# A change to a kernel

A Trainium2 kernel in Tile for eight cores. Each change is traced through the code before it is run; then its result is given, and at the end why.

## The inputs

From the reference program:

~~~python
D_MODEL = 2048
BATCH = 1
SEQ = 512
DEPTH = 1
BRANCH_W = D_MODEL // 2
HEAD_DIM = 128
N_HEADS_A = BRANCH_W // HEAD_DIM
DH_A = HEAD_DIM // 2
DV_A = HEAD_DIM
N_HEADS_B = BRANCH_W // HEAD_DIM
N_KV_B = N_HEADS_B // 4
GROUP_B = N_HEADS_B // N_KV_B
DH_B = HEAD_DIM
ROPE_THETA = 10000.0
GRID_W = 64
Q_BLOCK = 128
EPS = 1e-6
COL_SIZES = (
    N_HEADS_A * 2 * DH_A,
    N_HEADS_A * 2 * DH_A,
    N_HEADS_A * DV_A,
    BRANCH_W,
    N_HEADS_B * DH_B,
    N_KV_B * DH_B,
    N_KV_B * DH_B,
    BRANCH_W,
    D_MODEL,
    D_MODEL,
)
COL_TOTAL = int(sum(COL_SIZES))
SPLIT_POINTS = tuple(int(c) for c in np.cumsum(COL_SIZES)[:-1])
kernel_name = "hybrid_gated_diffattn_axialgqa_block"
_drawn_inputs = setup_float32
def setup_float32(seed: int = 0) -> dict:
    key = jax.random.key(0)
    ks = jax.random.split(key, 16)
    f32 = jnp.float32
    x = jax.random.normal(ks[0], (BATCH, SEQ, D_MODEL), f32)
    norm_g = 1.0 + 0.01 * jax.random.normal(ks[1], (DEPTH, D_MODEL), f32)
    w_in = jax.random.normal(ks[2], (DEPTH, D_MODEL, COL_TOTAL), f32) * D_MODEL ** -0.5
    lambda_q1 = 0.1 * jax.random.normal(ks[3], (DEPTH, DH_A), f32)
    lambda_k1 = 0.1 * jax.random.normal(ks[4], (DEPTH, DH_A), f32)
    lambda_q2 = 0.1 * jax.random.normal(ks[5], (DEPTH, DH_A), f32)
    lambda_k2 = 0.1 * jax.random.normal(ks[6], (DEPTH, DH_A), f32)
    subln_g = 1.0 + 0.01 * jax.random.normal(ks[7], (DEPTH, DV_A), f32)
    q_norm_g = 1.0 + 0.01 * jax.random.normal(ks[8], (DEPTH, DH_B), f32)
    k_norm_g = 1.0 + 0.01 * jax.random.normal(ks[9], (DEPTH, DH_B), f32)
    w_out_a = jax.random.normal(ks[10], (DEPTH, BRANCH_W, D_MODEL), f32) * BRANCH_W ** -0.5
    w_out_b = jax.random.normal(ks[11], (DEPTH, BRANCH_W, D_MODEL), f32) * BRANCH_W ** -0.5
    w_o = jax.random.normal(ks[12], (DEPTH, D_MODEL, D_MODEL), f32) * D_MODEL ** -0.5
    final_g = 1.0 + 0.01 * jax.random.normal(ks[13], (D_MODEL,), f32)
    return {"x": x, "norm_g": norm_g, "w_in": w_in,
            "lambda_q1": lambda_q1, "lambda_k1": lambda_k1,
            "lambda_q2": lambda_q2, "lambda_k2": lambda_k2,
            "subln_g": subln_g, "q_norm_g": q_norm_g, "k_norm_g": k_norm_g,
            "w_out_a": w_out_a, "w_out_b": w_out_b, "w_o": w_o, "final_g": final_g}
def setup_float32(seed=0):
    import zlib
    import numpy as np
    out = dict(_drawn_inputs(seed))
    spreads = {}
    factors = {'norm_g': 8.0,
     'lambda_q1': 8.0,
     'lambda_k1': 5.961,
     'lambda_q2': 8.0,
     'lambda_k2': 2.728,
     'subln_g': 8.0,
     'q_norm_g': 8.0,
     'k_norm_g': 8.0,
     'final_g': 5.551}
    for name, (base, spread) in spreads.items():
        noise = np.random.default_rng([zlib.crc32(name.encode()), seed]).standard_normal(out[name].shape)
        drawn = base * np.exp(spread * noise) if base else spread * noise
        out[name] = __import__('jax').numpy.asarray(drawn.astype(out[name].dtype))
    for name, factor in factors.items():
        out[name] = (out[name] * factor).astype(out[name].dtype)
    return out
def setup_inputs():
    return {k: jnp.asarray(v).astype(jnp.bfloat16) for k, v in setup_float32(0).items()}
~~~

## The kernel

This version passes the check below.

~~~python
import numpy as np
from concourse import mybir
import concourse.bass as bass
from concourse.masks import make_identity
BF = mybir.dt.bfloat16
F16 = mybir.dt.float16
F32 = mybir.dt.float32
I32 = mybir.dt.int32
AF = mybir.ActivationFunctionType
OP = mybir.AluOpType
AX = mybir.AxisListType
EPS = 1e-6
GROUPS = [list(range(8))]
def input_shard_spec():
    return {}
def _tables():
    inv = 1.0 / (10000.0 ** (np.arange(0, 64, 2, dtype=np.float32) / np.float32(64)))
    s = np.arange(512, dtype=np.float32)
    angs = [s[:, None] * inv, np.floor(s / 64)[:, None] * inv, (s % 64)[:, None] * inv]
    cos = np.concatenate([np.concatenate([np.cos(a), np.cos(a)], 1) for a in angs], 1)
    sin = np.concatenate([np.concatenate([-np.sin(a), np.sin(a)], 1) for a in angs], 1)
    both = np.stack([cos, sin], 1).reshape(4, 128, 2, 192).transpose(1, 2, 0, 3)
    return np.ascontiguousarray(both.reshape(128, 2 * 4 * 192)).astype(np.float16)
def kernel(tc, ins, outs):
    nc = tc.nc
    x, w = ins["x"], ins["w_in"]
    tab = nc.inline_tensor(_tables(), name="ropetab")
    out = outs[0]
    pid_sp = nc.sync.partition_id()
    o128 = nc.sync.snap(pid_sp * 128)
    o64 = nc.sync.snap(pid_sp * 64)
    o256 = nc.sync.snap(pid_sp * 256)
    g2 = nc.vector.snap((nc.vector.partition_id() // 4) * 2)
    g2p = nc.gpsimd.snap((nc.gpsimd.partition_id() // 4) * 2)
    with (
        tc.sbuf_pool(name="sb", bufs=1) as sb,
        tc.psum_pool(name="ps", bufs=1) as ps,
        tc.manual_schedule(
            engines={mybir.EngineType.PE, mybir.EngineType.DVE, mybir.EngineType.Activation}
        ),
    ):
        def t(shape, dt, name, bufs=None, tag=None):
            kw = {}
            if bufs:
                kw = dict(bufs=bufs, tag=tag or name)
            return sb.tile(shape, dt, name=name, **kw)
        def acc(name, tag="f"):
            return ps.tile([128, 512], F32, name=name, tag=tag, bufs=2)
        def po(name, shape=(128, 512)):
            return ps.tile(list(shape), F32, name=name, tag="o", bufs=2)
        turn = [0]
        def bank(name):
            turn[0] += 1
            return ps.tile([128, 512], F32, name=name, tag=("tp", "kv")[turn[0] % 2], bufs=1)
        def rsqrt_steps(dst, src, n, scale, tagp):
            v = t([128, n], F32, tagp + "_v")
            h = t([128, n], F32, tagp + "_h")
            y = t([128, n], F32, tagp + "_y")
            q = t([128, n], F32, tagp + "_q")
            nc.vector.tensor_scalar(v[:], src, scale, EPS, op0=OP.mult, op1=OP.add)
            yield
            nc.vector.tensor_scalar(
                y[:].bitcast(I32), v[:].bitcast(I32), 1, None, op0=OP.logical_shift_right
            )
            nc.vector.tensor_scalar(h[:], v[:], -0.5, None, op0=OP.mult)
            yield
            nc.vector.tensor_scalar(
                y[:].bitcast(I32), y[:].bitcast(I32), -1.0, float(0x5F3759DF),
                op0=OP.mult, op1=OP.add,
            )
            for it in range(2):
                yield
                nc.vector.tensor_tensor(q[:], y[:], y[:], op=OP.mult)
                yield
                nc.vector.tensor_tensor(q[:], q[:], h[:], op=OP.mult)
                yield
                nc.vector.scalar_tensor_tensor(
                    dst if it == 1 else y[:], q[:], 1.5, y[:], op0=OP.add, op1=OP.mult
                )
        def rsqrt(*args):
            for _ in rsqrt_steps(*args):
                pass
        xt = t([128, 4, 2048], BF, "xt", bufs=1, tag="xm")
        gn16 = t([16, 128], BF, "gn16")
        w1 = t([128, 16, 4, 128], BF, "w1", bufs=1, tag="w1")
        wkv = t([128, 16, 64], BF, "wkv")
        wz = t([128, 16, 2, 128], BF, "wz", bufs=1, tag="wz")
        wg = t([128, 16, 2, 256], BF, "wg")
        woa = t([128, 8, 256], BF, "woa")
        wob = t([128, 8, 256], BF, "wob")
        wo = t([128, 16, 256], BF, "wo")
        rt = t([128, 2, 4, 192], F16, "rt", bufs=1, tag="rt")
        lam4 = t([128, 4, 64], BF, "lam4")
        gq = t([128, 128], BF, "gq")
        gk = t([128, 128], BF, "gk")
        gs = t([128, 128], BF, "gs")
        gf = t([128, 256], BF, "gf")
        xr = x[0].rearrange("(s p) d -> p s d", p=128)
        wr = w[0].rearrange("(k p) c -> p k c", p=128)
        def load_x(c):
            nc.sync.dma_start(
                out=xt[:, :, c * 256:(c + 1) * 256], in_=xr[:, :, c * 256:(c + 1) * 256]
            )
        def load_gate(j, base, kk, n):
            ks = slice(n * kk, n * kk + n)
            nc.sync.dma_start(out=wg[:, ks, j, :], in_=wr[:, ks, bass.ds(o256 + base, 256)])
        def load_w1(k, n):
            ks = slice(k, k + n)
            for j, base in enumerate((0, 1024, 4096, 2048)):
                nc.sync.dma_start(
                    out=w1[:, ks, j, :], in_=wr[:, ks, bass.ds(o128 + base, 128)]
                )
        load_x(0)
        nc.scalar.dma_start(out=gn16[:], in_=ins["norm_g"][0].rearrange("(k p) -> k p", p=128))
        load_x(1)
        for c in range(8):
            load_gate(0, 6656, c, 2)
            load_w1(2 * c, 2)
            if c % 2 == 0:
                ks = slice(2 * c, 2 * c + 4)
                nc.sync.dma_start(out=wkv[:, ks, :], in_=wr[:, ks, bass.ds(o64 + 5120, 64)])
            if c < 6:
                load_x(c + 2)
            if c == 4:
                nc.sync.dma_start(out=rt[:], in_=tab[:, :].rearrange("p (a s c) -> p a s c", a=2, s=4))
                for tl, n in ((gq, "q_norm_g"), (gk, "k_norm_g"), (gs, "subln_g")):
                    nc.sync.dma_start(out=tl[:], in_=ins[n][0].partition_broadcast(128))
        for j, n in enumerate(("lambda_q1", "lambda_k1", "lambda_q2", "lambda_k2")):
            nc.sync.dma_start(out=lam4[:, j, :], in_=ins[n][0].partition_broadcast(128))
        for kk in range(4):
            for j, base in enumerate((3072, 5632)):
                ks = slice(4 * kk, 4 * kk + 4)
                nc.sync.dma_start(
                    out=wz[:, ks, j, :], in_=wr[:, ks, bass.ds(o128 + base, 128)]
                )
        for kk in range(4):
            load_gate(1, 8704, kk, 4)
        for tl, n in ((woa, "w_out_a"), (wob, "w_out_b")):
            nc.sync.dma_start(
                out=tl[:],
                in_=ins[n][0].rearrange("(k p) c -> p k c", p=128)[:, :, bass.ds(o256, 256)],
            )
        for kk in range(2):
            ks = slice(8 * kk, 8 * kk + 8)
            nc.sync.dma_start(
                out=wo[:, ks, :],
                in_=ins["w_o"][0].rearrange("(k p) c -> p k c", p=128)[:, ks, bass.ds(o256, 256)],
            )
        xres = t([128, 4, 256], BF, "xres", bufs=1, tag="rt")
        nc.sync.dma_start(out=xres[:], in_=xr[:, :, bass.ds(o256, 256)])
        nc.sync.dma_start(
            out=gf[:], in_=ins["final_g"][bass.ds(o256, 256)].partition_broadcast(128)
        )
        idb = t([128, 128], BF, "idb")
        idh = t([128, 128], F16, "idh")
        onesh = t([128, 128], F16, "onesh")
        epst = t([128, 1], F32, "epst")
        nc.vector.memset(epst[:], EPS)
        warm = t([128, 512], BF, "warm", bufs=1, tag="junk")
        nc.vector.memset(warm[:], 0.0)
        wp = bank("wp")
        for i in range(8):
            nc.tensor.matmul(wp[:], warm[:, 0:128], warm[:], start=True, stop=True)
        make_identity(nc, idb[:])
        nc.vector.tensor_copy(idh[:], idb[:])
        nc.vector.memset(onesh[:], 1.0)
        xpb = [
            b[:].bitcast(BF).rearrange("p (h s c) -> p h s c", h=2, s=4)[:, 0]
            for b in (bank("xpb0"), po("xpb1"))
        ]
        nc.tensor.transpose(xpb[1][:, 0, 0:16], gn16[:], idb[0:16, 0:16])
        gT = t([128, 16], F32, "gT")
        nc.vector.tensor_copy(gT[:], xpb[1][:, 0, 0:16])
        xT = t([128, 16, 512], F16, "xT")
        qkv = [acc(f"qkv{s}", "sf"[s % 2]) for s in range(4)]
        kvp = bank("kvp")
        gpa = po("gpa")
        junk = t([128, 512], BF, "junk", bufs=1, tag="junk")
        ss = t([128, 4, 4], F32, "ss")
        def xpose(k):
            for s in range(4):
                nc.tensor.transpose(xpb[k % 2][:, s, :], xt[:, s, k * 128:(k + 1) * 128], idb[:])
            src = xpb[k % 2].rearrange("p a b -> p (a b)")
            nc.vector.tensor_scalar(xT[:, k, :], src, gT[:, k:k + 1], None, op0=OP.mult)
        def squares(h):
            for s in range(4):
                nc.scalar.activation(
                    junk[:], xt[:, s, h * 512:(h + 1) * 512], AF.Square, accum_out=ss[:, s, h:h + 1]
                )
        def proj_gate(k):
            nc.tensor.matmul(
                gpa[:], wg[:, k, 0, 0:128], xT[:, k, :], start=(k == 0), stop=(k == 15)
            )
        def proj_kv(k, s):
            nc.tensor.matmul(
                kvp[:, s * 64:(s + 1) * 64], xT[:, k, s * 128:(s + 1) * 128], wkv[:, k, :],
                start=(k == 0 and s == 0), stop=(k == 15), skip_group_check=True,
            )
        def proj(k, s):
            nc.tensor.matmul(
                qkv[s][:], xT[:, k, s * 128:(s + 1) * 128], w1[:, k].rearrange("p a b -> p (a b)"),
                start=(k == 0), stop=(k == 15),
            )
        TAIL = 12
        for h in range(4):
            squares(h)
        for k in range(4):
            xpose(k)
        done = 4
        for k in range(TAIL):
            proj_gate(k)
            for s in range(4):
                proj(k, s)
                if s == 1 and k == 10:
                    xpose(done)
                    done += 1
            for s in range(4):
                proj_kv(k, s)
            if done < 16:
                xpose(done)
                done += 1
        assert done == 16
        sst = t([128, 4], F32, "sst")
        nc.vector.reduce_sum(sst[:], ss[:], axis=AX.X)
        rstd = t([128, 4], F32, "rstd")
        rsqrt(rstd[:], sst[:], 4, 1.0 / 2048, "rx")
        hrstd = t([128, 4], F32, "hrstd")
        nc.vector.tensor_scalar(hrstd[:], rstd[:], 0.5, None, op0=OP.mult)
        dgr = t([128, 4, 128], F16, "dgr")
        for s in range(4):
            nc.vector.tensor_scalar(dgr[:, s, :], idh[:], rstd[:, s:s + 1], None, op0=OP.mult)
        lprod = t([128, 2, 64], F32, "lprod")
        nc.vector.tensor_tensor(lprod[:], lam4[:, 0::2, :], lam4[:, 1::2, :], op=OP.mult)
        lsum = t([128, 2], F32, "lsum")
        nc.vector.reduce_sum(lsum[:], lprod[:], axis=AX.X)
        lexp = t([128, 2], F32, "lexp")
        nc.scalar.activation(lexp[:], lsum[:], AF.Exp)
        nlam = t([128, 1], F32, "nlam")
        nc.vector.scalar_tensor_tensor(
            nlam[:], lexp[:, 1:2], -0.2, lexp[:, 0:1], op0=OP.add, op1=OP.subtract
        )
        tabf = t([128, 2, 4, 384], F16, "tabf")
        tabk = t([128, 2, 4, 128], F16, "tabk")
        def swapped(ap):
            return ap.rearrange("p (b h f) -> p b h f", h=2, f=32)[:, :, ::-1, :]
        def blocks(ap):
            return ap.rearrange("p (b h f) -> p b h f", h=2, f=32)
        gsw = t([128, 2, 128], BF, "gsw")
        for j, g in enumerate((gq, gk)):
            nc.gpsimd.tensor_copy(blocks(gsw[:, j, :]), swapped(g[:]))
        for a in range(2):
            nc.gpsimd.tensor_copy(
                tabf[:, a, :, 0:256].rearrange("p s (b c) -> p s b c", b=4),
                rt[:, a, :, 0:64].unsqueeze(2).to_broadcast([128, 4, 4, 64]),
            )
            for j, dst, g in ((0, tabf[:, a, :, 256:384], gq), (1, tabk[:, a], gk)):
                gg = g[:] if a == 0 else gsw[:, j, :]
                nc.gpsimd.tensor_tensor(
                    dst, rt[:, a, :, 64:192], gg.unsqueeze(1).to_broadcast([128, 4, 128]), op=OP.mult
                )
        kvm = t([128, 256], F16, "kvm")
        kvall = t([128, 8, 256], F16, "kvall")
        oallA = t([128, 8, 512], BF, "oallA")
        oallB = t([128, 8, 512], BF, "oallB")
        mallt = t([128, 2, 8, 512], BF, "mallt", bufs=1, tag="xm")
        mall = [mallt[:, h] for h in range(2)]
        fallt = t([128, 4, 8, 258], BF, "fallt")
        def send(cc, j, dst, src):
            inc = cc.remote_dma_broadcast_einops(
                dst, src, remote_sem=cc.sems[j], repeat="R p f -> S p R f"
            )
            cc.wait_inc(cc.sems[j], inc, acquire=[dst])
        X = t([128, 4, 512], F16, "X")
        R = t([128, 4, 384], F16, "R")
        qTA = t([128, 512], F16, "qTA")
        kTA = t([128, 512], F16, "kTA")
        kqTB = t([128, 2, 512], F16, "kqTB")
        kTB, qTB = kqTB[:, 0], kqTB[:, 1]
        ssqk = t([128, 8], F32, "ssqk")
        rqk = t([128, 8], F32, "rqk")
        scq = t([128, 4], F32, "scq")
        ZA = t([128, 4, 128], BF, "ZA")
        ZB = t([128, 4, 128], BF, "ZB")
        thg = t([128, 2, 2, 512], BF, "thg")
        rbc = t([128, 512], F16, "rbc")
        Rq = t([128, 4, 128], F16, "Rq")
        def rope(s):
            nc.scalar.activation(X[:, s, :], qkv[s][:], AF.Copy, scale=rstd[:, s:s + 1])
            t1 = t([128, 384], F16, "t1", bufs=2)
            t2 = t([128, 384], F16, "t2", bufs=2)
            nc.vector.tensor_tensor(t1[:], X[:, s, 0:384], tabf[:, 0, s, :], op=OP.mult)
            nc.vector.tensor_tensor(
                blocks(t2[:]), swapped(X[:, s, 0:384]), blocks(tabf[:, 1, s, :]), op=OP.mult
            )
            nc.vector.tensor_tensor(R[:, s, :], t1[:], t2[:], op=OP.add)
            jq = t([128, 128], F16, "jq", bufs=2)
            nc.scalar.activation(jq[:], X[:, s, 256:384], AF.Square, accum_out=ssqk[:, s:s + 1])
        def halves(b, dt=F16):
            return b[:].bitcast(dt).rearrange("p (h s c) -> p h s c", h=2, s=4)
        def rope_T(s):
            for j in range(2):
                nc.tensor.transpose(rT[j][:, s, :], R[:, s, j * 128:(j + 1) * 128], idh[:])
        def flat(ap):
            return ap.rearrange("p a b -> p (a b)")
        later = []
        def z_post(s, zp):
            th_z = t([128, 256], F32, "th_z", bufs=2)
            zs = t([128, 256], F32, "zs", bufs=2)
            za = t([128, 128], F32, "za", bufs=2)
            def one():
                nc.scalar.activation(th_z[:], zp[:, 0:256], AF.Tanh, scale=hrstd[:, s:s + 1])
            def two():
                nc.vector.scalar_tensor_tensor(
                    zs[:], th_z[:], 1.0, zp[:, 0:256], op0=OP.add, op1=OP.mult
                )
                nc.gpsimd.tensor_scalar(ZB[:, s, :], zs[:, 128:256], hrstd[:, s:s + 1], None, op0=OP.mult)
                nc.gpsimd.tensor_scalar(za[:], zs[:, 0:128], hrstd[:, s:s + 1], 0.8, op0=OP.mult, op1=OP.mult)
                nc.gpsimd.tensor_tensor(ZA[:, s, :], za[:], gs[:], op=OP.mult)
            later.append([one, two])
        def gate_act(b, c, src):
            gt = t([128, 512], F32, "gt", bufs=2)
            def one():
                nc.vector.tensor_tensor(gt[:], src, rbc[:], op=OP.mult)
            def two():
                nc.scalar.activation(thg[:, b, c, :], gt[:], AF.Tanh, scale=0.5)
            later.append([one, two])
        def run_later(n=1):
            for _ in range(n):
                for steps in list(later):
                    steps.pop(0)()
                    if not steps:
                        later.remove(steps)
        def filler():
            for s in range(4):
                zp = acc(f"zp{s}")
                for k in range(16):
                    nc.tensor.matmul(
                        zp[:, 0:256], xT[:, k, s * 128:(s + 1) * 128],
                        wz[:, k].rearrange("p a b -> p (a b)"), start=(k == 0), stop=(k == 15),
                    )
                    if k == 15:
                        z_post(s, zp)
                    yield 1
            for b, c in ((0, 1), (1, 0), (1, 1)):
                gp = acc(f"gp{b}{c}")
                for k in range(16):
                    nc.tensor.matmul(
                        gp[:], wg[:, k, b, c * 128:(c + 1) * 128], xT[:, k, :],
                        start=(k == 0), stop=(k == 15),
                    )
                    if k == 15:
                        gate_act(b, c, gp[:])
                    yield 2
        fillit = filler()
        filled = [0]
        def fill(n):
            while n > 0:
                step = next(fillit, None)
                if step is None:
                    return
                n -= step
                filled[0] += step
        denA = t([128, 4, 2], F32, "denA")
        denB = t([128, 4], F32, "denB")
        kr = t([128, 4, 128], F16, "kr")
        vB = t([128, 4, 128], F16, "vB")
        kn = t([128, 4, 128], F16, "kn")
        def a_score(q, h):
            sp = acc(f"sA{q}{h}", "s")
            nc.tensor.matmul(
                sp[:], qTA[64 * h:64 * h + 64, q * 128:(q + 1) * 128],
                kTA[64 * h:64 * h + 64, :], start=True, stop=True,
            )
            return sp
        def row_max(sp):
            nb = t([128, 1], F32, "nb", bufs=4)
            nc.vector.reduce_max(nb[:], sp[:], axis=AX.X, negate=True)
            return nb
        def expo(sp, nb, h, den):
            P = t([128, 512], BF, f"P{h}", bufs=2)
            nc.scalar.activation(P[:], sp[:], AF.Exp, bias=nb[:], accum_out=den)
            return P
        def a_T(q, P1, P2, dg):
            pt = bank(f"ptA{q}")
            for kb in range(4):
                ks = slice(kb * 128, (kb + 1) * 128)
                nc.tensor.matmul(pt[:, ks], P1[:, ks], dg[:, 0], start=True, stop=False)
                nc.tensor.matmul(pt[:, ks], P2[:, ks], dg[:, 1], start=False, stop=True)
            return pt
        def pv(o, q, PT, V):
            for kb in range(4):
                nc.tensor.matmul(
                    o[:, q * 128:(q + 1) * 128], PT[:, kb * 128:(kb + 1) * 128], V(kb),
                    start=(kb == 0), stop=(kb == 3),
                )
        def b_kv_steps():
            nc.vector.tensor_copy(
                kr[:].rearrange("p s (i c) -> p i s c", i=2),
                kvall[:, bass.ds(g2, 2), :].rearrange("p i (s c) -> p i s c", s=4),
            )
            k1 = t([128, 512], F16, "k1")
            k2 = t([128, 512], F16, "k2")
            krf = flat(kr[:])
            nc.gpsimd.tensor_tensor(k1[:], krf, flat(tabk[:, 0]), op=OP.mult)
            nc.gpsimd.tensor_tensor(blocks(k2[:]), swapped(krf), blocks(flat(tabk[:, 1])), op=OP.mult)
            nc.gpsimd.tensor_tensor(k1[:], k1[:], k2[:], op=OP.add)
            for s in range(4):
                jk = t([128, 128], F16, "jk", bufs=2)
                nc.scalar.activation(jk[:], kr[:, s, :], AF.Square, accum_out=ssqk[:, 4 + s:5 + s])
            yield
            yield from rsqrt_steps(rqk[:], ssqk[:], 8, 1.0 / 128, "rqk")
            yield
            nc.vector.tensor_scalar(scq[:], rqk[:, 0:4], 128.0 ** -0.5, None, op0=OP.mult)
            nc.gpsimd.tensor_tensor(
                kn[:], k1[:].rearrange("p (s c) -> p s c", s=4),
                rqk[:, 4:8].unsqueeze(2).to_broadcast([128, 4, 128]), op=OP.mult,
            )
            nc.gpsimd.tensor_tensor(
                Rq[:], R[:, :, 256:384], scq[:].unsqueeze(2).to_broadcast([128, 4, 128]), op=OP.mult
            )
            nc.gpsimd.tensor_copy(
                vB[:].rearrange("p s (i c) -> p i s c", i=2),
                kvall[:, bass.ds(g2p + 4, 2), :].rearrange("p i (s c) -> p i s c", s=4),
            )
        def b_qkT():
            pk = halves(bank("pk"))
            for j, src in enumerate((kn, Rq)):
                for s in range(4):
                    nc.tensor.transpose(pk[:, j, s, :], src[:, s, :], idh[:])
            nc.vector.tensor_copy(
                kqTB[:].rearrange("p a b -> p (a b)"), pk.rearrange("p j s c -> p (j s c)")
            )
        def b_score(q):
            sp = acc(f"sB{q}", "s")
            nc.tensor.matmul(sp[:], qTB[:, q * 128:(q + 1) * 128], kTB, start=True, stop=True)
            return sp
        def b_T(q, PB):
            pt = halves(bank(f"ptB{q}"), BF)[:, 0]
            for kb in range(4):
                nc.tensor.transpose(pt[:, kb, :], PB[:, kb * 128:(kb + 1) * 128], idb[:])
            PT = t([128, 512], BF, "PT", bufs=2)
            nc.vector.tensor_copy(PT[:], flat(pt))
            return PT
        ro = t([128, 4], F32, "ro")
        so = t([128, 4], F32, "so")
        def subln_steps():
            ri = t([128, 4], F32, "ri")
            sn = t([128, 4], F32, "sn")
            nc.vector.tensor_tensor(ri[:], denA[:, :, 0], denA[:, :, 1], op=OP.mult)
            yield
            nc.vector.reciprocal(ri[:], ri[:])
            yield
            nc.vector.tensor_tensor(sn[:], ri[:], ri[:], op=OP.mult)
            yield
            nc.vector.tensor_tensor(sn[:], sn[:], so[:], op=OP.mult)
            yield
            yield from rsqrt_steps(ro[:], sn[:], 4, 1.0 / 128, "ro")
            yield
            nc.vector.tensor_tensor(ro[:], ro[:], ri[:], op=OP.mult)
        def o_square(oA, q):
            jo = t([128, 128], BF, "jo", bufs=2)
            nc.scalar.activation(jo[:], oA[:, q * 128:(q + 1) * 128], AF.Square, accum_out=so[:, q:q + 1])
        def gate_o(og, q, o, sc, Z):
            nc.vector.scalar_tensor_tensor(
                og[:, q, :], o[:, q * 128:(q + 1) * 128], sc[:, q:q + 1], Z[:, q, :],
                op0=OP.mult, op1=OP.mult,
            )
        def gate_T(p, og, q):
            nc.tensor.transpose(p[:, q, :], og[:, q, :], idb[:])
        def step(it, n):
            for _ in range(n):
                next(it, None)
        with tc.collective(
            replica_groups=GROUPS,
            shared_outs=[kvall[:], oallA[:], oallB[:], mallt[:], fallt[:]], sems=9,
        ) as cc:
            for k in range(TAIL, 16):
                for s in range(4):
                    proj_kv(k, s)
            nc.vector.tensor_tensor(
                kvm[:].rearrange("p (s c) -> p s c", s=4),
                kvp[:, 0:256].rearrange("p (s c) -> p s c", s=4),
                rstd[:].unsqueeze(2).to_broadcast([128, 4, 64]), op=OP.mult,
            )
            send(cc, 0, kvall[:], kvm[:])
            rbp = bank("rbp")
            for s in range(4):
                for k in range(TAIL, 16):
                    proj(k, s)
                if s == 0:
                    for k in range(TAIL, 16):
                        proj_gate(k)
                    for i in range(4):
                        nc.tensor.matmul(
                            rbp[:, i * 128:(i + 1) * 128], onesh[:], dgr[:, i, :], start=True, stop=True
                        )
                    nc.scalar.copy(rbc[:], rbp[:])
                    rTb = halves(bank("rT"))
                    rT = [rTb[:, 0], rTb[:, 1]]
                rope(s)
                if s == 3:
                    rope_T(0)
            fill(3)
            rope_T(1)
            fill(5)
            rope_T(2)
            fill(5)
            rope_T(3)
            nc.scalar.copy(kTA[:], flat(rT[1]))
            nc.vector.tensor_scalar(qTA[:], flat(rT[0]), 0.125, None, op0=OP.mult)
            gate_act(0, 0, gpa[:])
            run_later()
            fill(5)
            sA = [a_score(0, 0), a_score(0, 1)]
            run_later()
            oA = po("oA")
            oB = po("oB")
            vA = lambda kb: X[:, kb, 384:512]
            vBf = lambda kb: vB[:, kb, :]
            nb = [row_max(sA[0]), row_max(sA[1])]
            bkv = b_kv_steps()
            P = [expo(sA[h], nb[h], h, denA[:, 0, h:h + 1]) for h in range(2)]
            fill(8)
            PTs = [None] * 4
            FA, FA2, FB = 6, 3, 4
            for q in range(4):
                nxt = [a_score(q + 1, 0)] if q < 3 else [b_score(0)]
                fill(FA)
                nbn = [row_max(nxt[0])]
                dg = t([128, 2, 128], BF, "dg", bufs=2)
                nc.vector.tensor_scalar(
                    dg[:, 1], idb[:], denA[:, q, 0:1], nlam[:], op0=OP.mult, op1=OP.mult
                )
                nc.vector.tensor_scalar(dg[:, 0], idb[:], denA[:, q, 1:2], None, op0=OP.mult)
                nxt.append(a_score(q + 1, 1) if q < 3 else b_score(1))
                fill(FA2)
                if q > 0:
                    pv(oA, q - 1, PTs[q - 1], vA)
                pt = a_T(q, P[0], P[1], dg)
                nbn.append(row_max(nxt[1]))
                if q < 3:
                    P = [expo(nxt[h], nbn[h], h, denA[:, q + 1, h:h + 1]) for h in range(2)]
                else:
                    P = [expo(nxt[h], nbn[h], 0, denB[:, h:h + 1]) for h in range(2)]
                PTs[q] = t([128, 512], BF, "PT", bufs=2)
                nc.scalar.copy(PTs[q][:], pt[:])
                if q == 0:
                    step(bkv, 1)
                elif q == 1:
                    step(bkv, 100)
                if q == 2:
                    b_qkT()
                run_later()
            ogA = t([128, 4, 128], BF, "ogA")
            ogB = t([128, 4, 128], BF, "ogB")
            rdB = t([128, 4], F32, "rdB")
            sub = subln_steps()
            PTb = [None] * 4
            for q in range(4):
                PTb[q] = b_T(q, P[0])
                P = P[1:]
                if q == 0:
                    fill(2)
                    pv(oA, 3, PTs[3], vA)
                else:
                    pv(oB, q - 1, PTb[q - 1], vBf)
                    fill(2)
                if q < 2:
                    sp = b_score(q + 2)
                    nbq = row_max(sp)
                    P.append(expo(sp, nbq, 0, denB[:, q + 2:q + 3]))
                if q == 1:
                    for i in range(4):
                        o_square(oA, i)
                if q >= 1:
                    step(sub, 5)
                run_later()
                fill(FB)
            pv(oB, 3, PTb[3], vBf)
            fill(64 - filled[0])
            step(sub, 100)
            run_later(2)
            pA = halves(bank("oTA"), BF)[:, 0]
            pB = halves(bank("oTB"), BF)[:, 0]
            oTA = t([128, 512], BF, "oTsA")
            oTB = t([128, 512], BF, "oTsB")
            for q in range(4):
                gate_o(ogA, q, oA, ro, ZA)
            nc.vector.reciprocal(rdB[:], denB[:])
            fill(8)
            for q in range(4):
                gate_T(pA, ogA, q)
            nc.scalar.copy(oTA[:], flat(pA))
            send(cc, 1, oallA[:], oTA[:])
            for q in range(4):
                gate_o(ogB, q, oB, rdB, ZB)
            fill(8)
            for q in range(4):
                gate_T(pB, ogB, q)
            nc.scalar.copy(oTB[:], flat(pB))
            send(cc, 2, oallB[:], oTB[:])
            fill(16)
            run_later(2)
            fill(32)
            run_later(2)
            fill(1000)
            run_later(2)
            for h in range(2):
                hs = slice(h * 256, (h + 1) * 256)
                ys = []
                for b, (wt, oall) in enumerate(((woa, oallA), (wob, oallB))):
                    y = acc(f"y{h}{b}", "fs"[b])
                    for c in range(2):
                        for k in range(8):
                            nc.tensor.matmul(
                                y[:, c * 256:(c + 1) * 256], wt[:, k, c * 128:(c + 1) * 128],
                                oall[:, k, hs], start=(k == 0), stop=(k == 7),
                            )
                    m = t([128, 2, 256], BF, f"m{b}", bufs=2)
                    nc.vector.scalar_tensor_tensor(
                        m[:], thg[:, b, :, hs], 1.0, y[:].rearrange("p (c s) -> p c s", c=2),
                        op0=OP.add, op1=OP.mult,
                    )
                    ys.append(m)
                mT = t([128, 512], BF, "mT", bufs=2)
                nc.vector.tensor_tensor(
                    mT[:], ys[0][:].rearrange("p c s -> p (c s)"), ys[1][:].rearrange("p c s -> p (c s)"), op=OP.add
                )
                send(cc, 3 + h, mall[h], mT[:])
            ots = t([128, 2, 8, 256], BF, "ots", bufs=1, tag="wz")
            for s in range(4):
                h, sl = s // 2, s % 2
                yo = acc(f"yo{s}")
                for k in range(16):
                    lo = (k % 2) * 256 + sl * 128
                    nc.tensor.matmul(
                        yo[:, 0:256], mall[h][:, k // 2, lo:lo + 128],
                        wo[:, k, :], start=(k == 0), stop=(k == 15),
                    )
                fin = t([128, 258], BF, "fin", bufs=2)
                xn = t([128, 256], F32, "xn", bufs=2)
                nc.vector.scalar_tensor_tensor(
                    xn[:], yo[:, 0:256], 0.5, xres[:, s, :], op0=OP.mult, op1=OP.add
                )
                jf = t([128, 256], BF, "jf", bufs=2)
                fsq = t([128, 1], F32, "fsq", bufs=2)
                nc.scalar.activation(jf[:], xn[:], AF.Square, accum_out=fsq[:])
                nc.vector.tensor_tensor(fin[:, 0:256], xn[:], gf[:], op=OP.mult)
                nc.vector.tensor_copy(fin[:, 256:257], fsq[:])
                nc.vector.tensor_tensor(fin[:, 257:258], fsq[:], fin[:, 256:257], op=OP.subtract)
                fall = fallt[:, s]
                send(cc, 5 + s, fall, fin[:])
                fs = t([128, 1], F32, f"fs{s}")
                nc.vector.reduce_sum(fs[:], fall[:, :, 256:258], axis=AX.XY)
                fr = t([128, 1], F32, f"fr{s}")
                nc.scalar.activation(fr[:], fs[:], AF.Sqrt, bias=epst[:], scale=1.0 / 2048)
                nc.vector.reciprocal(fr[:], fr[:])
                ot = ots[:, s % 2]
                nc.vector.tensor_scalar(ot, fall[:, :, 0:256], fr[:], None, op0=OP.mult)
                nc.sync.dma_start(
                    out=out[0, s * 128:(s + 1) * 128, :], in_=ot.rearrange("p r c -> p (r c)")
                )
~~~

## The check

Each version is built for the chip and then run in the instruction-level simulator with its race detector on. The run must end, and the outputs must be finite and agree with the reference within bounds. A version can fail by a data race, a semaphore race, a deadlock, NaN or inf, wrong values, a read of memory that it has not written, or a refusal by the build. The simulator fills memory that was never written with NaN and refuses most reads of bytes that still belong to an earlier tile. Tile gives a tile its slot at its first write; tiles of one tag take their slots in the order in which the code first writes them, while other ready work may be reordered; a deadlock over slots is found when the kernel is built. The race detector takes semaphore waits and drains, with what follows from them, as order. Queue order serves between TensorE's matmuls and transposes, except in the row-tile case below; on another engine it does not order a compute instruction's write after an earlier compute instruction's read, whatever the distance. It also counts as data races, when nothing orders them, two engines on one PSUM bank and 32-partition quadrant, reads included; two matmuls from different row tiles of one tiling mode into one bank and quadrant; and two Pool instructions in which different Q7 cores both read or both write the same 16 partitions, the cores being counted from each operand's start partition. A wait on an engine's compute instruction covers its earlier compute instructions. Most reads of SBUF or PSUM bytes last written under another tensor's name are refused, padding included.

## Change 1, to the kernel above

~~~diff
--- before.py
+++ after.py
@@ -106,7 +106,7 @@
             nc.sync.dma_start(out=wg[:, ks, j, :], in_=wr[:, ks, bass.ds(o256 + base, 256)])
         def load_w1(k, n):
             ks = slice(k, k + n)
-            for j, base in enumerate((0, 1024, 4096, 2048)):
+            for j, base in enumerate((4096, 0, 1024, 2048)):
                 nc.sync.dma_start(
                     out=w1[:, ks, j, :], in_=wr[:, ks, bass.ds(o128 + base, 128)]
                 )
@@ -114,22 +114,23 @@
         nc.scalar.dma_start(out=gn16[:], in_=ins["norm_g"][0].rearrange("(k p) -> k p", p=128))
         load_x(1)
         for c in range(8):
-            load_gate(0, 6656, c, 2)
+            ks = slice(2 * c, 2 * c + 4)
+            if c % 2 == 0:
+                load_gate(0, 6656, c // 2, 4)
             load_w1(2 * c, 2)
             if c % 2 == 0:
-                ks = slice(2 * c, 2 * c + 4)
                 nc.sync.dma_start(out=wkv[:, ks, :], in_=wr[:, ks, bass.ds(o64 + 5120, 64)])
             if c < 6:
                 load_x(c + 2)
-            if c == 4:
-                nc.sync.dma_start(out=rt[:], in_=tab[:, :].rearrange("p (a s c) -> p a s c", a=2, s=4))
-                for tl, n in ((gq, "q_norm_g"), (gk, "k_norm_g"), (gs, "subln_g")):
-                    nc.sync.dma_start(out=tl[:], in_=ins[n][0].partition_broadcast(128))
-        for j, n in enumerate(("lambda_q1", "lambda_k1", "lambda_q2", "lambda_k2")):
-            nc.sync.dma_start(out=lam4[:, j, :], in_=ins[n][0].partition_broadcast(128))
-        for kk in range(4):
+        def load_small():
+            nc.scalar.dma_start(out=rt[:], in_=tab[:, :].rearrange("p (a s c) -> p a s c", a=2, s=4))
+            for tl, n in ((gq, "q_norm_g"), (gk, "k_norm_g"), (gs, "subln_g")):
+                nc.scalar.dma_start(out=tl[:], in_=ins[n][0].partition_broadcast(128))
+            for j, n in enumerate(("lambda_q1", "lambda_k1", "lambda_q2", "lambda_k2")):
+                nc.scalar.dma_start(out=lam4[:, j, :], in_=ins[n][0].partition_broadcast(128))
+        for kk in range(2):
             for j, base in enumerate((3072, 5632)):
-                ks = slice(4 * kk, 4 * kk + 4)
+                ks = slice(8 * kk, 8 * kk + 8)
                 nc.sync.dma_start(
                     out=wz[:, ks, j, :], in_=wr[:, ks, bass.ds(o128 + base, 128)]
                 )
@@ -146,11 +147,6 @@
                 out=wo[:, ks, :],
                 in_=ins["w_o"][0].rearrange("(k p) c -> p k c", p=128)[:, ks, bass.ds(o256, 256)],
             )
-        xres = t([128, 4, 256], BF, "xres", bufs=1, tag="rt")
-        nc.sync.dma_start(out=xres[:], in_=xr[:, :, bass.ds(o256, 256)])
-        nc.sync.dma_start(
-            out=gf[:], in_=ins["final_g"][bass.ds(o256, 256)].partition_broadcast(128)
-        )
         idb = t([128, 128], BF, "idb")
         idh = t([128, 128], F16, "idh")
         onesh = t([128, 128], F16, "onesh")
@@ -204,6 +200,8 @@
         TAIL = 12
         for h in range(4):
             squares(h)
+            if h == 1:
+                load_small()
         for k in range(4):
             xpose(k)
         done = 4
@@ -250,14 +248,19 @@
             nc.gpsimd.tensor_copy(blocks(gsw[:, j, :]), swapped(g[:]))
         for a in range(2):
             nc.gpsimd.tensor_copy(
-                tabf[:, a, :, 0:256].rearrange("p s (b c) -> p s b c", b=4),
+                tabf[:, a, :, 128:384].rearrange("p s (b c) -> p s b c", b=4),
                 rt[:, a, :, 0:64].unsqueeze(2).to_broadcast([128, 4, 4, 64]),
             )
-            for j, dst, g in ((0, tabf[:, a, :, 256:384], gq), (1, tabk[:, a], gk)):
+            for j, dst, g in ((0, tabf[:, a, :, 0:128], gq), (1, tabk[:, a], gk)):
                 gg = g[:] if a == 0 else gsw[:, j, :]
                 nc.gpsimd.tensor_tensor(
                     dst, rt[:, a, :, 64:192], gg.unsqueeze(1).to_broadcast([128, 4, 128]), op=OP.mult
                 )
+        xres = t([128, 4, 256], BF, "xres", bufs=1, tag="rt")
+        nc.sync.dma_start(out=xres[:], in_=xr[:, :, bass.ds(o256, 256)])
+        nc.sync.dma_start(
+            out=gf[:], in_=ins["final_g"][bass.ds(o256, 256)].partition_broadcast(128)
+        )
         kvm = t([128, 256], F16, "kvm")
         kvall = t([128, 8, 256], F16, "kvall")
         oallA = t([128, 8, 512], BF, "oallA")
@@ -294,12 +297,12 @@
             )
             nc.vector.tensor_tensor(R[:, s, :], t1[:], t2[:], op=OP.add)
             jq = t([128, 128], F16, "jq", bufs=2)
-            nc.scalar.activation(jq[:], X[:, s, 256:384], AF.Square, accum_out=ssqk[:, s:s + 1])
+            nc.scalar.activation(jq[:], X[:, s, 0:128], AF.Square, accum_out=ssqk[:, s:s + 1])
         def halves(b, dt=F16):
             return b[:].bitcast(dt).rearrange("p (h s c) -> p h s c", h=2, s=4)
         def rope_T(s):
             for j in range(2):
-                nc.tensor.transpose(rT[j][:, s, :], R[:, s, j * 128:(j + 1) * 128], idh[:])
+                nc.tensor.transpose(rT[j][:, s, :], R[:, s, (j + 1) * 128:(j + 2) * 128], idh[:])
         def flat(ap):
             return ap.rearrange("p a b -> p (a b)")
         later = []
@@ -416,7 +419,7 @@
                 rqk[:, 4:8].unsqueeze(2).to_broadcast([128, 4, 128]), op=OP.mult,
             )
             nc.gpsimd.tensor_tensor(
-                Rq[:], R[:, :, 256:384], scq[:].unsqueeze(2).to_broadcast([128, 4, 128]), op=OP.mult
+                Rq[:], R[:, :, 0:128], scq[:].unsqueeze(2).to_broadcast([128, 4, 128]), op=OP.mult
             )
             nc.gpsimd.tensor_copy(
                 vB[:].rearrange("p s (i c) -> p i s c", i=2),
~~~

### Trace

1. The diff, in order.
 - `load_w1`: the column bases become `(4096, 0, 1024, 2048)`, which permutes slot `j` of `w1`.
 - Load loop: gate loads become 4 k-rows wide at even `c`; `ks` is set on every trip.
 - `rt`, `gq`, `gk`, `gs` and `lam4` loads go into `load_small()`, issued from `nc.scalar`.
 - `wz` loads go from 4 chunks of 4 to 2 chunks of 8.
 - `xres` (tag "rt") and `gf` loads are removed from their early place.
 - `load_small()` is called after `squares(1)`.
 - `tabf`: the A table goes to columns 128:384, the gq table to 0:128.
 - `xres` and `gf` loads are placed after the `tabf`/`tabk` builds.
 - `jq` reads `X[:, s, 0:128]`; `rope_T` reads column block `j + 1`; `Rq` reads `R[:, :, 0:128]`.

2. Column permutation. `COL_SIZES` gives starts qA 0, kA 1024, vA 2048, zA 3072, qB 4096, kB 5120, vB 5376, zB 5632, gates 6656 and 8704. With the new bases, `w1[:, k]` flattened is qB in 0:128, qA in 128:256, kA in 256:384, vA in 384:512. `proj` multiplies all 512 columns into `qkv[s]`, and `X[:, s, :]` copies them in that order. The question is whether any consumer keeps an old position.
 - `vA = lambda kb: X[:, kb, 384:512]`: vA was last before and is last now.
 - `rope` uses `X[:, s, 0:384]` with `tabf[:, 0, s, :]`, 384 wide. Columns 0:128 need the axial table times gq, and 128:384 the sequence table. The new `tabf` supplies exactly that.
 - `rope_T`: j=0 reads `R[:, s, 128:256]` = qA into `rT[0]`; j=1 reads 256:384 = kA into `rT[1]`. `qTA` comes from `rT[0]` and `kTA` from `rT[1]`, so they match.
 - `jq` squares 0:128 = qB into `ssqk[:, 0:4]`, from which `scq` is formed. `Rq` takes `R` 0:128 = qB.
 Every reader of `X`, `R` and `tabf` has been visited, so none keeps an old position.

3. Table blocks. `blocks(tabf[:, 1, s, :])` splits 384 into six blocks of 64, each 2×32. `swapped` exchanges the halves of each 64. The boundary at 128 is a multiple of 64, so qB occupies blocks 0 and 1 and the A heads blocks 2 to 5. The first copy's destination is 256 columns, `b=4`, c=64, matching `[128, 4, 4, 64]`. For a=1 the gq factor is `gsw[:, 0, :]`, the swapped gain, to go with the swapped X. The two writes cover 0:384 with no overlap. `tabk` still uses `gk` and is not shifted. This closes on `tabf[:, a, :, 0:128]` and `tabf[:, a, :, 128:384]`.

4. Gate loads. `load_gate(0, 6656, c // 2, 4)` makes `ks = slice(n * kk, n * kk + n)`: c=0 gives 0:4, c=2 gives 4:8, c=4 gives 8:12, c=6 gives 12:16. All 16 k of `wg[:, :, 0, :]` are written once; j=1 is still loaded by four calls of 4. Inside `load_gate` and `load_w1`, `ks` is local, so the outer `ks` does not leak. The outer `ks` feeds `wkv` at even c: 0:4, 4:8, 8:12, 12:16. At c=7 it would be 14:18, but nothing uses it then. Coverage holds.

5. `wz`: kk=0 writes 0:8 and kk=1 writes 8:16, for j=0 (3072) and j=1 (5632). Rows are 256-byte runs: 128 partitions × 8 = 1024 runs over 16 engines, 64 each. A gate load is 512 runs, 32 each. The Trainium skill's DMA page sets 65,535 descriptors per engine for SP and ACT queues; both are far below.

6. `load_small` on the ACT queue. Are the operands legal there? `rt` is F16 from an F16 table, and the gains and lambdas are BF into BF, so no cast occurs; the skill's DMA page ties casts and accumulation to GpSimd and allows plain copies from ACT. No access uses `o128`, `o64` or `o256`, which are registers snapped on `nc.sync`; all offsets are static. `partition_broadcast(128)` repeats a source, which that page permits. `xres` and `gf`, which do use `o256`, stay on `nc.sync`.

7. Are the small tiles written before their first read in code? The call stands in the `squares` loop at h=1. First readers are `lprod` (`lam4`), the `gsw` copies (`gq`, `gk`), the `tabf` builds (`rt`), and `z_post` (`gs`). All are later in the code, so each read follows its writer and gets a wait on the DMA. `lam4` gets four DMAs for j=0..3, filling all 256 columns.

8. Can the ACT order lock? ACT is under the manual schedule, so the order is the `gn16` DMA, squares(0), squares(1), nine DMA issues (rt, three gains, four lambdas: 1+3+4 = 8).

9. Correction to step 8: the count is eight issues. squares(0) and (1) read `xt` columns 0:1024, from `load_x(0)` to `load_x(3)` on SP, which need no data from ACT. The eight DMAs write fresh slots. DVE's `lprod` waits for `lam4`, and ACT's `lexp` waits for `lsum`, later in ACT's order. PE's `xpose` and `proj` need only `xt`, `gT`, `w1`, `wg` and `wkv`. Every edge points to earlier work, so no cycle forms.

10. Tag "rt", bufs=1. `rt` is first written in `load_small`; `xres` first written after the `tabf`/`tabk` loops. Code order is rt then xres, and the two tiles exchange the single slot in that order. `rt`'s last accessors are the Pool copies and multiplies with `rt[:, a, :, 0:64]` and `rt[:, a, :, 64:192]`, all above the new `xres` line. The `xres` DMA must wait for those, and they wait only on `load_small` and `gsw`. Could an SP wait hold up something the Pool needs? All weight loads precede `xres` in code; behind it are `gf` and the output stores, which no Pool table build needs. No deadlock. The slot size is unchanged: rt 3072 bytes, xres 2048.

11. Late readers. `xres[:, s, :]` and `gf[:]` are read only in the final `for s in range(4)` loop, far after the new writes. `ots` takes tag "wz" after `wz`'s readers in `filler`, whose matmuls have all been issued by `fill(1000)`; the `wz` change alters only how it is filled.

12. Races. Moved DMAs write disjoint slices, and their tiles carry tracked dependencies. The Pool `tabf` writes all start at partition 0 over 128 partitions, so core k stays on the same 16 partitions in every operand. `Rq` on Pool reads `R` at partition 0 likewise. No PSUM bank changes tag or order: `rope_T` alters only its SBUF source columns.

13. Weighing. The column permutation is consistent at every reader. The riskiest new access is the `xres` DMA into `rt`'s slot after `rt`'s load moved to ACT; it closes on the placement of `xres = t(...)` below the last `rt` read and on the ACT order in step 9. No fault was found, so the forecast is a pass.

Verdict before the run: it passes the check (chance of passing: 95 in 100).

### Result

The version passed the check.

## Why change 1 passed

A near version deadlocked:

~~~text
concourse.bass_interp.DeadlockException: Deadlock detected!
Tile mallt_466 (needed by I-489, InstRemoteDMABroadcastHostgenTriggerAnt from kernel.py::479) is waiting for a slot of tag 'xm' of pool 'sb' (bufs=1); all of that tag's slots are held by xt_108.
Tile rt_117 (needed by I-211, InstDMACopy from kernel.py::129) is waiting for a slot of tag 'rt' (without tag= or offset=, a tile's tag is its name) of pool 'sb' (bufs=1); all of that tag's slots are held by xres_168.
If the tiles on a line above must be live at the same time, raise bufs= for their tag or give some of them another tag.
[cut]
~~~

From that version to this one (the hunks that bear on the fault; 2 others are left out):

~~~diff
--- before.py
+++ after.py
@@ -151,9 +148,4 @@
                 in_=ins["w_o"][0].rearrange("(k p) c -> p k c", p=128)[:, ks, bass.ds(o256, 256)],
             )
-        xres = t([128, 4, 256], BF, "xres", bufs=1, tag="rt")
-        nc.sync.dma_start(out=xres[:], in_=xr[:, :, bass.ds(o256, 256)])
-        nc.sync.dma_start(
-            out=gf[:], in_=ins["final_g"][bass.ds(o256, 256)].partition_broadcast(128)
-        )
         idb = t([128, 128], BF, "idb")
         idh = t([128, 128], F16, "idh")
@@ -265,4 +257,9 @@
                     dst, rt[:, a, :, 64:192], gg.unsqueeze(1).to_broadcast([128, 4, 128]), op=OP.mult
                 )
+        xres = t([128, 4, 256], BF, "xres", bufs=1, tag="rt")
+        nc.sync.dma_start(out=xres[:], in_=xr[:, :, bass.ds(o256, 256)])
+        nc.sync.dma_start(
+            out=gf[:], in_=ins["final_g"][bass.ds(o256, 256)].partition_broadcast(128)
+        )
         kvm = t([128, 256], F16, "kvm")
         kvall = t([128, 8, 256], F16, "kvall")
~~~

The riskiest place is tag "rt" with `bufs=1`, shared by `rt` and `xres`. The rule, from the stated Tile behaviour: a slot is taken at first write, in code order within a tag. Here `load_small()` writes `rt` inside the `squares` loop, and `xres = t([128, 4, 256], BF, "xres", bufs=1, tag="rt")` with its DMA now stands after the table builds. So `rt` gets the slot first, its readers are Pool work that does not need `xres`, and the slot then passes on.

The near version kept the `xres` DMA before the `squares` loop, and no printed hunk moves `load_small()`, which stands inside that loop. `xres` was then written first, and its only reader is the final `xn` operation, which needs `tabf` and so `rt`. The message reports the slot: `rt_117` waits for tag 'rt', held by `xres_168`.

Its other line, `mallt_466` waiting for `xt_108`, likely follows: ACT is manually ordered, so the blocked `rt` DMA holds back later `squares`, which read `xt`.

The kernel before the change also had `xres` above the `tabf` builds, but its `rt` load stood earlier still, so the order of first writes protected it. The column permutation is consistent at every reader.

The trace in hindsight. The forecast was right. Step 10 decided it: `rt` is written before `xres` in the one slot, and the users of `rt` need nothing from `xres`. Step 2 closed the column permutation.

Step 8's "nine DMA issues" is false: one table, three gains and four lambdas make eight, as step 9 corrects. Step 9's "need only `xt`, `gT`, `w1`, `wg` and `wkv`" is false: `xpose` also reads `idb[:]`, and `proj` reads `xT`. Neither tile waits for the eight loads on ACT, so the conclusion stands.

The pass settles the slot and cycle doubts of steps 8 to 10 and the value doubts of steps 2 and 3 for the simulator; chip behaviour is not run.

To carry over. When a load is moved and its tile shares a one-slot tag, compare the code order of the first writes of both tiles, and check that the earlier holder's last reader does not depend on the later one.
